# A change to a kernel

A Trainium2 kernel in Tile. Each change is traced through the code before it is run; then its result is given, and at the end why.

## The inputs

From the reference program:

~~~python
D_MODEL = 2048
BATCH = 1
SEQ = 256
DEPTH = 2
N_MIXERS = 2
N_MLSTM = (DEPTH + 1) // 2
N_FOX = DEPTH // 2
MLSTM_HEADS = 4
MLSTM_DQK = D_MODEL // (2 * MLSTM_HEADS)
MLSTM_DV = D_MODEL // MLSTM_HEADS
MLSTM_QK = MLSTM_HEADS * MLSTM_DQK
MLSTM_V = MLSTM_HEADS * MLSTM_DV
MLSTM_IN = 2 * MLSTM_QK + 2 * MLSTM_V + 2 * MLSTM_HEADS
MLSTM_CHUNK = 64
GATE_SOFTCAP = 15.0
FOX_HEAD_DIM = 128
FOX_HEADS = D_MODEL // FOX_HEAD_DIM
FOX_IN = 3 * D_MODEL + FOX_HEADS
Q_BLOCK = 128
FFN_MULT = 256
D_FF = ((8 * D_MODEL + 3 * FFN_MULT - 1) // (3 * FFN_MULT)) * FFN_MULT
EPS = 1e-6
kernel_name = "hybrid_mlstm_fox_adaln_trunk"
_drawn_inputs = setup_inputs
def setup_inputs(seed: int = 0) -> dict:
    key = jax.random.key(seed)
    ks = jax.random.split(key, 20)
    f32 = jnp.float32
    nrm = lambda k, shape, s: jax.random.normal(k, shape, f32) * s
    x = nrm(ks[0], (BATCH, SEQ, D_MODEL), 1.0)
    c = nrm(ks[1], (BATCH, D_MODEL), 1.0)
    ada_w = nrm(ks[2], (DEPTH, D_MODEL, 6 * D_MODEL), 0.5 * D_MODEL ** -0.5)
    ada_b = nrm(ks[3], (DEPTH, 6 * D_MODEL), 0.02)
    norm_mix_w = 1.0 + nrm(ks[4], (DEPTH, D_MODEL), 0.05)
    norm_ffn_w = 1.0 + nrm(ks[5], (DEPTH, D_MODEL), 0.05)
    mlstm_w_in = nrm(ks[6], (N_MLSTM, D_MODEL, MLSTM_IN), D_MODEL ** -0.5)
    b_i = nrm(ks[7], (N_MLSTM, MLSTM_HEADS), 0.1)
    b_f = jnp.linspace(3.0, 6.0, MLSTM_HEADS, dtype=f32)[None, :] + nrm(ks[8], (N_MLSTM, MLSTM_HEADS), 0.1)
    mlstm_b_gates = jnp.concatenate([b_i, b_f], axis=-1)
    mlstm_norm_w = 1.0 + nrm(ks[9], (N_MLSTM, MLSTM_V), 0.05)
    mlstm_w_out = nrm(ks[10], (N_MLSTM, MLSTM_V, D_MODEL), MLSTM_V ** -0.5)
    fox_w_in = nrm(ks[11], (N_FOX, D_MODEL, FOX_IN), D_MODEL ** -0.5)
    fox_b_f = 4.0 + nrm(ks[12], (N_FOX, FOX_HEADS), 0.5)
    fox_w_out = nrm(ks[13], (N_FOX, D_MODEL, D_MODEL), D_MODEL ** -0.5)
    ffn_w_gate_up = nrm(ks[14], (DEPTH, D_MODEL, 2 * D_FF), D_MODEL ** -0.5)
    ffn_w_down = nrm(ks[15], (DEPTH, D_FF, D_MODEL), D_FF ** -0.5)
    final_norm_w = 1.0 + nrm(ks[16], (D_MODEL,), 0.05)
    return {"x": x, "c": c, "ada_w": ada_w, "ada_b": ada_b,
            "norm_mix_w": norm_mix_w, "norm_ffn_w": norm_ffn_w,
            "mlstm_w_in": mlstm_w_in, "mlstm_b_gates": mlstm_b_gates,
            "mlstm_norm_w": mlstm_norm_w, "mlstm_w_out": mlstm_w_out,
            "fox_w_in": fox_w_in, "fox_b_f": fox_b_f, "fox_w_out": fox_w_out,
            "ffn_w_gate_up": ffn_w_gate_up, "ffn_w_down": ffn_w_down,
            "final_norm_w": final_norm_w}
def setup_inputs(seed=0):
    import zlib
    import numpy as np
    out = dict(_drawn_inputs(seed))
    spreads = {}
    factors = {'norm_mix_w': 3.048, 'mlstm_norm_w': 6.476, 'fox_b_f': 82.288}
    for name, (base, spread) in spreads.items():
        noise = np.random.default_rng([zlib.crc32(name.encode()), seed]).standard_normal(out[name].shape)
        drawn = base * np.exp(spread * noise) if base else spread * noise
        out[name] = __import__('jax').numpy.asarray(drawn.astype(out[name].dtype))
    for name, factor in factors.items():
        out[name] = (out[name] * factor).astype(out[name].dtype)
    return out
~~~

## The kernel

This version passes the check below. Parts that the changes do not touch are left out, as marked.

~~~python
from contextlib import ExitStack
from itertools import chain
import concourse.bass as bass
import concourse.tile as tile
from concourse import mybir
from concourse._compat import with_exitstack
from concourse.masks import make_identity
F32 = mybir.dt.float32
F32R = mybir.dt.float32r
BF16 = mybir.dt.bfloat16
AF = mybir.ActivationFunctionType
ALU = mybir.AluOpType
AX = mybir.AxisListType
ET = mybir.EngineType
P = 128
T = 256
D = 2048
KT = D // P
DFF = 5632
EPS = 1e-6
X_CUTS = ((0, 4), (4, 8), (8, 12), (12, 15), (15, 16))
NEG = -1e30
QN = (6, 9)
CFG = dict(first=4, pace=(1.0, 1.0, 1.0), n2=4, lr=(0.9, 0.9, 0.95, 1.0, 1.15), sr=0.95, nsplit=11,
    r0=(0.75, 0.7, 0.8, 0.5), fr=0.66, r1=(0.3, 0.3, 0.3, 0.3))
@with_exitstack
def kernel_body(
    ctx: ExitStack,
    tc: tile.TileContext,
    x, c, ada_w, params, w_in, w_gates, b_gates, w_out,
    fox_in, fox_gates, fox_b, fox_out, gate_up, down, final_norm_w, out,
):
    nc = tc.nc
    const = ctx.enter_context(tc.tile_pool(name="const", bufs=1))
    slots = ctx.enter_context(tc.tile_pool(name="slots", bufs=16))
    rawp = ctx.enter_context(tc.tile_pool(name="rawp", bufs=5))
    splitp = ctx.enter_context(tc.tile_pool(name="splitp", bufs=4))
    tmp = ctx.enter_context(tc.tile_pool(name="tmp", bufs=4))
    att = ctx.enter_context(tc.tile_pool(name="att", bufs=1))
    psum = ctx.enter_context(tc.tile_pool(name="psum", bufs=6, space=bass.MemoryType.PSUM))
    aux = ctx.enter_context(tc.tile_pool(name="aux", bufs=2, space=bass.MemoryType.PSUM))
    dram = ctx.enter_context(tc.tile_pool(name="dram", bufs=4, space=bass.MemoryType.DRAM))
    n_name = [0]
    def nm(s):
        n_name[0] += 1
        return f"{s}_{n_name[0]}"
    def slot(dt=F32):
        return slots.tile([P, 1024], dt, tag="slot", name=nm("slot"))
    def bank():
        return psum.tile([P, 512], F32, tag="mm", name=nm("mm"))
    def abank():
        return aux.tile([P, 512], F32, tag="aux", name=nm("aux"))
    def t512():
        return tmp.tile([P, 512], F32, tag="t512", name=nm("t512"))
    def t256():
        return t512()[:, :T]
    def small(shape, tag, dt=F32, bufs=2):
        return att.tile(shape, dt, tag=tag, name=nm(tag), bufs=bufs)
    ident = const.tile([P, P], F32, name="ident")
    make_identity(nc, ident)
    identb = const.tile([P, P], BF16, name="identb")
    make_identity(nc, identb)
    ones = const.tile([P, P], F32, name="ones")
    nc.gpsimd.memset(ones, 1.0)
    eps_t = const.tile([P, 1], F32, name="eps_t")
    nc.gpsimd.memset(eps_t, EPS)
    sel = const.tile([96, 16], BF16, name="sel")
    nc.gpsimd.memset(sel, 0.0)
# ... lines 69 to 73 left out
    mask = const.tile([P, P], BF16, name="mask")
    nc.gpsimd.memset(mask, 0.0)
    nc.gpsimd.affine_select(
        out=mask, in_=mask, pattern=[[-1, P]], compare_op=ALU.is_ge,
        fill=NEG, base=0, channel_multiplier=1,
    )
    crow = slot()[:1, :]
    crow2 = slot()[:1, :]
    nc.scalar.dma_start(crow, c[:, :1024])
    nc.scalar.dma_start(crow2, c[:, 1024:])
    prm = const.tile([P, 272], F32, name="prm")
    bg_m = const.tile([64, 1], F32, name="bg_m")
    nc.vector.memset(bg_m, 0.0)
    nc.gpsimd.dma_start(bg_m[0:4, :], b_gates[0, 0:4][:, None])
    nc.gpsimd.dma_start(bg_m[32:36, :], b_gates[0, 4:8][:, None])
    bg_f = const.tile([16, 1], F32, name="bg_f")
    nc.gpsimd.dma_start(bg_f, fox_b[0][:, None])
    mods = [const.tile([P, 96], F32, name=f"mods{i}") for i in range(2)]
    acc = [const.tile([P, 96], F32, name=f"acc{i}") for i in range(2)]
    g_raw = const.tile([P, KT, 8], F32, name="g_raw")
    junk0 = const.tile([P, 1], F32, name="junk0")
    R = const.tile([P, T], F32, name="R")
    X = const.tile([P, 2, D], F32, name="X")
    xs = [slot().rearrange("p (k t) -> p k t", t=T) for _ in range(4)]
    xT = [xs[k // 4][:, k % 4, :] for k in range(KT)]
    hT = const.tile([P, KT, 2 * T], F32R, name="hT")
    start_order = ctx.enter_context(ExitStack())
    start_order.enter_context(tc.manual_schedule(engines={ET.PE, ET.DVE, ET.Activation, ET.SP}))
    for i, (k0, k1) in enumerate(X_CUTS):
        nc.sync.dma_start(xs[k0 // 4][:, k0 % 4 : (k1 - 1) % 4 + 1, :], x[:, k0:k1, :])
        if i == 1:
            nc.sync.dma_start(prm, params)
    nc.gpsimd.dma_start(g_raw, w_gates)
    cs = const.tile([P, D], F32, name="cs")
    nc.vector.memset(junk0, 0.0)
    nc.scalar.activation(junk0, junk0, AF.Silu)
    cps = []
    for i, row in enumerate((crow, crow2)):
        for j in range(2):
            ps = bank()
            nc.tensor.matmul(
                ps, ones[:1, :P], row[:, 512 * j : 512 * (j + 1)], start=True, stop=True
            )
            cps.append(ps)
    def squares(i, eng):
        k0, k1 = X_CUTS[i]
        src = xs[k0 // 4][:, k0 % 4 : (k1 - 1) % 4 + 1, :].rearrange("p k t -> p (k t)")
        s = slot()[:, : (k1 - k0) * T]
        if eng is nc.scalar:
            nc.scalar.square(s, src)
        else:
            nc.vector.tensor_tensor(s, src, src, op=ALU.mult)
        return s
    def cond(i):
        nc.scalar.activation(cs[:, 512 * i : 512 * (i + 1)], cps[i], AF.Silu)
    sq = squares(0, nc.vector)
    s1 = squares(1, nc.scalar)
    cond(0)
    nc.vector.tensor_tensor(sq, sq, s1, op=ALU.add)
    s2 = squares(2, nc.scalar)
    cond(1)
    nc.vector.tensor_tensor(sq, sq, s2, op=ALU.add)
    s3 = squares(3, nc.scalar)
    s_end = squares(4, nc.scalar)
    cond(2)
    nc.vector.tensor_tensor(sq[:, : 3 * T], sq[:, : 3 * T], s3, op=ALU.add)
    cond(3)
    nw_mix = [prm[:, 0:16], prm[:, 16:32]]
    nw_ffn = [prm[:, 32:48], prm[:, 48:64]]
    nw_hs = prm[:, 64:80]
    adb = [prm[:, 80:176], prm[:, 176:272]]
    SH1, SC1, G1, SH2, SC2, G2 = range(6)
    for layer in range(2):
        for vec, nw in ((SC1, nw_mix), (SC2, nw_ffn)):
            b = adb[layer][:, 16 * vec : 16 * vec + 16]
            nc.vector.scalar_tensor_tensor(
                out=b, in0=b, scalar=1.0, in1=nw[layer], op0=ALU.add, op1=ALU.mult
            )
    def set_mods(layer, vec, k0, n):
        j = slice(16 * vec + k0, 16 * vec + k0 + n)
        m, a, b = mods[layer][:, j], acc[layer][:, j], adb[layer][:, j]
        if vec in (SC1, SC2):
            nw = (nw_mix if vec == SC1 else nw_ffn)[layer][:, k0 : k0 + n]
            if n == 1:
                nc.vector.scalar_tensor_tensor(
                    out=m, in0=a, scalar=nw, in1=b, op0=ALU.mult, op1=ALU.add
                )
                return
            nc.vector.tensor_tensor(m, a, nw, op=ALU.mult)
            a = m
        nc.vector.tensor_tensor(m, a, b, op=ALU.add)
    def ada_tile(layer, vec, k):
        j = 16 * vec + k
        raw = rawp.tile([P, D], F32, tag="raw", name=nm("ada"))
        nc.sync.dma_start(raw, ada_w[layer, j])
        nc.vector.scalar_tensor_tensor(
            out=raw, in0=raw, scalar=1.0, in1=cs, op0=ALU.mult, op1=ALU.mult,
            accum_out=acc[layer][:, j : j + 1],
        )
    background = []
    credit = [0.0]
    done = set()
    def want(layer, *vecs, halves=(0, 1)):
        for q in (q for h in halves for q in (2 * h, 2 * h + 1)):
            for v in vecs:
                background.extend((layer, v, k) for k in range(4 * q, 4 * q + 4))
    pending = []
    def grow_all():
        while pending:
            grow(*pending.pop(0))
    def bg(n):
        credit[0] += n
        while credit[0] >= 1.0 and background:
            credit[0] -= 1.0
            layer, v, k = background.pop(0)
            ada_tile(layer, v, k)
            if k % 4 == 3:
                set_mods(layer, v, k - 3, 4)
                done.add((layer, v, k // 4))
                if v in (G1, G2) and all((layer, v, q) in done for q in range(4)):
                    pending.append((layer, v))
        credit[0] = min(credit[0], 1.0)
    def need(layer, v, q):
        while (layer, v, q) not in done:
            assert background
            bg(1.0)
    steps = []
    later = []
    def settle(n=0):
        while len(later) > n:
            later.pop(0)()
    def drain(n=None):
        if steps:
            settle()
        for _ in range(len(steps) if n is None else min(n, len(steps))):
            steps.pop(0)()
    def tick(n, adv=1):
        drain(adv)
        grow_all()
        bg(n)
    def fetch(w, k0, nk, c0):
        raw = rawp.tile([P, nk, 512], F32, tag="raw", name=nm("raw"))
        nc.sync.dma_start(raw, w[c0 // 512, k0 // 4, :, k0 % 4 : k0 % 4 + nk, :])
        return raw
    def split(raw, j, aside=False):
        if aside:
            hi, lo = (slot(F32R).rearrange("p (k c) -> p k c", c=512) for _ in range(2))
        else:
            hi = splitp.tile([P, 2, 512], F32R, tag="hi", name=nm("hi"))
            lo = splitp.tile([P, 2, 512], F32R, tag="lo", name=nm("lo"))
        nc.scalar.copy(hi, raw[:, j : j + 2, :])
        nc.vector.tensor_tensor(lo, raw[:, j : j + 2, :], hi.bitcast(F32), op=ALU.subtract)
        return [(hi[:, i, :], lo[:, i, :]) for i in range(2)]
    def load_w(w, k0, nk, c0):
        raw = fetch(w, k0, nk, c0)
        return [p for j in range(0, nk, 2) for p in split(raw, j)]
    def mm_b(ps, hi, lo, rhs, first, last):
        def big():
            nc.tensor.matmul(ps, hi, rhs, start=first, stop=last, skip_group_check=True)
        def little():
            nc.tensor.matmul(
                ps[:, T:], lo, rhs[:, :T], start=False, stop=False, skip_group_check=True
            )
        if last:
# ... lines 238 to 242 left out
    def mm_t(ps, hi, lo, act, t, first, last):
        a = act[:, t * P : (t + 1) * P]
        b = act[:, T + t * P : T + (t + 1) * P]
        nc.tensor.matmul(ps, a, hi, start=first, stop=False, skip_group_check=True)
        nc.tensor.matmul(ps, a, lo, start=False, stop=False, skip_group_check=True)
        nc.tensor.matmul(ps, b, hi, start=False, stop=last, skip_group_check=True)
    def mm_a(ps, hi, lo, act, first, last):
        for t in range(2):
            mm_t(ps[t], hi, lo, act, t, first, last)
    def group_b(w, nk, c0, act, evac, bgn, adv=1):
        banks = [bank() for _ in range(4)]
        for k in range(0, nk, 4):
            ws = load_w(w, k, 4, c0)
            for m in range(4):
                cols = slice(m * P, (m + 1) * P)
                for j, (hi, lo) in enumerate(ws):
                    mm_b(
                        banks[m], hi[:, cols], lo[:, cols], act(k + j), k + j == 0, k + j == nk - 1
# ... lines 261 to 265 left out
    def flush():
        while late:
            late.pop(0)()
    def group_a(
        w, c0, act, bgn, adv=1, ka=0, kb=KT, row0=0, seed=None, banks=None, before=None, each=None
    ):
        begun = banks is not None or seed is not None
        if banks is None:
            banks = [bank() for _ in range(2)]
        if seed is not None:
            for t in range(2):
                nc.scalar.copy(banks[t], seed[:, t, :])
        for k in range(ka, kb, 4):
            if before:
                before(k)
            ws = load_w(w, row0 + k, 4, c0)
            flush()
            if each:
                each(k)
            for j, (hi, lo) in enumerate(ws):
                mm_a(banks, hi, lo, act(k + j), not begun and k + j == ka, k + j == kb - 1)
            tick(bgn, adv)
        return banks
    def copy_a(dst, banks):
        for t in range(2):
            nc.scalar.copy(dst[:, t, :], banks[t])
    def turned(src, i):
        ps = abank()
        for j in range(2):
            for t in range(2):
                nc.tensor.transpose(
                    ps[:, j * T + t * P : j * T + (t + 1) * P],
                    src[:, t, (2 * i + j) * P : (2 * i + j + 1) * P], ident,
                )
        return ps.rearrange("p (k t) -> p k t", t=T)
    def total(ps, out, scale=None):
        b = t256()
        nc.scalar.activation(b, ps[:, T:], AF.Copy, scale=1.0 if scale is None else scale)
        if scale is None:
            nc.vector.tensor_tensor(out, ps[:, :T], b, op=ALU.add)
        else:
            nc.vector.scalar_tensor_tensor(
                out=out, in0=ps[:, :T], scalar=scale, in1=b, op0=ALU.mult, op1=ALU.add
            )
    def split_act(src, dst):
        nc.scalar.copy(dst[:, :T], src)
        nc.vector.tensor_tensor(dst[:, T:], src, dst[:, :T].bitcast(F32), op=ALU.subtract)
    def rstd_from(ss, scale):
        r = small([P, 2], "rstd")[:, : ss.shape[1]]
        nc.scalar.activation(r, ss, AF.Sqrt, bias=eps_t, scale=scale)
        nc.vector.reciprocal(r, r)
        return r
    def ready_sqrt(src):
        junk = small([P, 1], "warm")
        nc.scalar.square(junk, src)
        nc.scalar.activation(junk, junk, AF.Sqrt)
    def norm_tile(k, layer, sc, sh):
        a = mods[layer][:, 16 * sc + k : 16 * sc + k + 1]
        b = mods[layer][:, 16 * sh + k : 16 * sh + k + 1]
        t1 = t256()
        nc.vector.scalar_tensor_tensor(
            out=t1, in0=xT[k], scalar=a, in1=R, op0=ALU.mult, op1=ALU.mult
        )
        dst = hT[:, k, :]
        nc.scalar.activation(dst[:, :T], t1, AF.Identity, bias=b)
        nc.vector.scalar_tensor_tensor(
            out=dst[:, T:], in0=t1, scalar=b, in1=dst[:, :T].bitcast(F32),
            op0=ALU.add, op1=ALU.subtract,
        )
    def h_act(k):
        return hT[:, k, :]
    rows = {}
    def grow(layer, vec):
        ps = abank()
        cols = mods[layer][:, 16 * vec : 16 * vec + 16]
        nc.tensor.transpose(ps[:16, :P], cols, ident)
        g = t512()[:16, :P]
        nc.scalar.copy(g, ps[:16, :P])
        flat = dram.tile([16, P], F32, tag="row", name=nm("row"))
        nc.gpsimd.dma_start(flat, g)
        if (layer, vec) == (1, G2):
            dst = [cs]
        else:
            dst = [slot() for _ in range(2)]
        src = flat.rearrange("a b -> (a b)")
        n = D // len(dst)
        for i, d in enumerate(dst):
            nc.gpsimd.dma_start(d, src[n * i : n * (i + 1)][None, :].to_broadcast([P, n]))
        rows[layer, vec] = [
            d[:, 512 * i : 512 * (i + 1)] for d in dst for i in range(n // 512)
        ]
    class Residual:
        def __init__(self, layer, g, last):
            for q in range(4):
                need(layer, g, q)
            grow_all()
            self.G, self.last = rows[layer, g], last
            if last:
                self.ss = small([P, 2, 4], "ss")
        def __call__(self, i, t, ps, squared=True):
            m = t512()
            cols = X[:, t, 512 * i : 512 * (i + 1)]
            nc.vector.tensor_tensor(m, ps, self.G[i], op=ALU.mult)
            nc.vector.tensor_tensor(cols, cols, m, op=ALU.add)
            if self.last and squared:
                self.square(i, t)
        def square(self, i, t):
            nc.scalar.activation(
                t512(), X[:, t, 512 * i : 512 * (i + 1)], AF.Square,
                accum_out=self.ss[:, t, i : i + 1],
            )
        def both(self, i, banks):
            for t in range(2):
                self(i, t, banks[t])
        def before_last(self):
            part = small([P, 2], "part")
            nc.vector.tensor_reduce(
                out=part, in_=self.ss[:, :, 0:3], axis=AX.X, op=ALU.add
            )
            self.bias = small([P, 2], "sbias")
            nc.vector.tensor_scalar(self.bias, part, 1.0 / D, EPS, op0=ALU.mult, op1=ALU.add)
        def rstd(self, t):
            r = small([P, 1], "rstd1")
            nc.scalar.activation(
                r, self.ss[:, t, 3:4], AF.Sqrt, bias=self.bias[:, t : t + 1], scale=1.0 / D
            )
            nc.vector.reciprocal(r, r)
            return r
    class Norm:
        def __init__(self, res, layer, sc, sh):
            self.res, self.layer, self.sc, self.sh = res, layer, sc, sh
            self.r, self.x, self.ps, self.f = {}, {}, {}, {}
        def rstd(self, t):
            self.r[t] = self.res.rstd(t)
        def scale(self, t, q, eng=None):
            if q % 2 == 0:
                self.x[t, q // 2] = slot()
            dst = self.x[t, q // 2][:, 512 * (q % 2) : 512 * (q % 2) + 512]
            src = X[:, t, 512 * q : 512 * (q + 1)]
            if q % 2 == 0:
                nc.vector.tensor_scalar(dst, src, self.r[t], None, op0=ALU.mult)
            else:
                nc.scalar.activation(dst, src, AF.Copy, scale=self.r[t])
        def turn(self, t, q, n=1):
            src = self.x[t, q // 2][:, 512 * (q % 2) : 512 * (q % 2) + 512]
            self.ps[t, q] = []
            for _ in range(n):
                ps = abank()
                for j in range(4):
                    cols = slice(j * P, (j + 1) * P)
                    nc.tensor.transpose(ps[:, cols], src[:, cols], ident)
                self.ps[t, q].append(ps)
        def one(self, dst, ps, q, j, eng):
            k = 4 * q + j
            m = mods[self.layer]
            a = m[:, 16 * self.sc + k : 16 * self.sc + k + 1]
            b = m[:, 16 * self.sh + k : 16 * self.sh + k + 1]
            src = ps[:, j * P : (j + 1) * P]
            if eng is nc.scalar:
                nc.scalar.activation(dst, src, AF.Identity, scale=a, bias=b)
            else:
                nc.vector.tensor_scalar(dst, src, a, b, op0=ALU.mult, op1=ALU.add)
        def high(self, t, q):
            need(self.layer, self.sc, q)
            need(self.layer, self.sh, q)
            self.f[t, q] = f = t512().rearrange("p (k t) -> p k t", t=P)
            for j in range(4):
                self.one(hT[:, 4 * q + j, t * P : (t + 1) * P], self.ps[t, q][0], q, j, nc.scalar)
                self.one(f[:, j, :], self.ps[t, q][1], q, j, nc.vector)
        def low(self, t, q):
            hi = hT[:, 4 * q : 4 * q + 4, t * P : (t + 1) * P]
            lo = hT[:, 4 * q : 4 * q + 4, T + t * P : T + (t + 1) * P]
            nc.vector.tensor_tensor(lo, self.f[t, q], hi.bitcast(F32), op=ALU.subtract)
        def affine(self, t, q):
            need(self.layer, self.sc, q)
            need(self.layer, self.sh, q)
            self.f[t, q] = f = t512().rearrange("p (k t) -> p k t", t=P)
            for j in range(4):
                self.one(
                    f[:, j, :], self.ps[t, q][0], q, j, nc.scalar if q % 2 == 0 else nc.vector
                )
            nc.scalar.copy(hT[:, 4 * q : 4 * q + 4, t * P : (t + 1) * P], f)
            self.low(t, q)
        def rest(self, t, q):
            self.turn(t, q)
            self.affine(t, q)
    def bridge(w, row0, nk, c0, act, res, i, norm, w2, heads, rate=0.0):
        tb = [bank() for _ in range(2)]
        for k in range(0, nk - 8, 4):
# ... lines 455 to 465 left out
        def last(t, *js):
            for j in js:
                mm_t(tb[t], *tail[j], act(nk - 8 + j), t, False, j == 7)
        hb = {c: [bank() for _ in range(2)] for c in heads[:2]}
        def begin(t, n):
            ps = hb[heads[n]][t]
            for j, (hi, lo) in enumerate(head[n]):
                a = h_act(j)[:, t * P : (t + 1) * P]
                nc.tensor.matmul(ps, a, hi, start=j == 0, stop=False, skip_group_check=True)
                nc.tensor.matmul(ps, a, lo, start=False, stop=False, skip_group_check=True)
            for j, (hi, lo) in enumerate(head[n]):
                b = h_act(j)[:, T + t * P : T + (t + 1) * P]
                nc.tensor.matmul(ps, b, hi, start=False, stop=False, skip_group_check=True)
# ... lines 479 to 511 left out
    def carry_on(w2, hb, norm, rate):
        todo = [(0, 2), (1, 2), (0, 3), (1, 3)]
        def each(k):
            if todo:
                norm.rest(*todo.pop(0))
            if todo:
                norm.scale(*todo[0])
        for k in (4, 8):
            for n, (c, banks) in enumerate(hb.items()):
                group_a(w2, c, h_act, rate, ka=k, kb=k + 4, banks=banks, each=each if n < 2 else None)
    def scratch(n):
        tiles = []
        def get():
            if not tiles:
                sl = slot()
                tiles.extend(sl[:n, T * i : T * (i + 1)] for i in range(4))
            return tiles.pop(0)
        return get
    def log_sigmoid(xv, new):
        e, u = new(), new()
        nc.scalar.activation(e, xv, AF.Abs)
        nc.scalar.activation(e, e, AF.Exp, scale=-1.0)
        nc.vector.tensor_scalar(u, e, 1.0, None, op0=ALU.add)
        nc.vector.scalar_tensor_tensor(
            out=e, in0=u, scalar=-1.0, in1=e, op0=ALU.add, op1=ALU.subtract
        )
        nc.scalar.activation(u, u, AF.Ln)
# ... lines 539 to 543 left out
    def split3(u, n, new):
        u3 = att.tile([96, T], BF16, tag="u3", name=nm("u3"), bufs=1)
# ... lines 546 to 549 left out
        nc.vector.tensor_copy(p, u)
        nc.scalar.copy(u3[0:n, :], p)
        nc.vector.tensor_tensor(r, u, p, op=ALU.subtract)
        nc.vector.tensor_copy(p2, r)
        nc.scalar.copy(u3[32 : 32 + n, :], p2)
        nc.vector.tensor_tensor(r, r, p2, op=ALU.subtract)
        nc.scalar.copy(u3[64 : 64 + n, :], r)
        return u3
    def gate_weights(raw, pieces):
        ws = []
        for k in range(0, KT, 8):
            g = slot(F32R).rearrange("p (k c) -> p k c", c=P)
            nc.gpsimd.memset(g.bitcast(F32), 0.0)
            s = 0
            for at, m in pieces:
                src = raw[:, k : k + 8, s : s + m]
                hi = g[:, :, at : at + m]
                nc.scalar.copy(hi, src)
                nc.vector.tensor_tensor(
                    g[:, :, 64 + at : 64 + at + m], src, hi.bitcast(F32), op=ALU.subtract
                )
                s += m
            for j in range(8):
                ws.append(g[:, j, :])
        return ws
    def gate_rows(gw, n, new):
        ps = bank()
        for k in range(KT):
            nc.tensor.matmul(ps, gw[k], h_act(k), start=k == 0, stop=k == KT - 1)
        g = new()[:n, :]
        b = new()[:n, :]
        nc.scalar.copy(b, ps[64 : 64 + n, :T])
        nc.vector.tensor_tensor(b, ps[:n, T:], b, op=ALU.add)
        nc.vector.tensor_tensor(g, ps[:n, :T], b, op=ALU.add)
        return g
    causal = ((0, P), (T, 2 * T))
    def logits(u3, h, ps, stop):
        nc.tensor.matmul(
            ps.rearrange("p (t s) -> p t s", t=2), sel[:, h : h + 1].to_broadcast([96, P]),
            u3[:, None, :].to_broadcast([96, 2, T]),
            start=True, stop=False, skip_group_check=True,
        )
        nc.tensor.matmul(
            ps.rearrange("p (b s) -> p b s", b=4)[:, 0::3, :], identb,
            mask[:, None, :].to_broadcast([P, 2, P]),
            start=False, stop=stop, skip_group_check=True,
        )
    packed = ((0, P), (P, 3 * P))
    def x_block(t, j):
        ps = abank()
        for i in range(4):
            nc.tensor.transpose(
                ps[:, i * P : (i + 1) * P], xT[4 * j + i][:, t * P : (t + 1) * P], ident
            )
        nc.scalar.copy(X[:, t, 512 * j : 512 * (j + 1)], ps)
    ready_sqrt(eps_t)
    x_block(0, 0)
    ssb = bank()
    parts = [sq[:, T * i : T * (i + 1)] for i in range(4)] + [s_end]
    for t in range(2):
        for i, src in enumerate(parts):
            nc.tensor.matmul(
                ssb[:, t : t + 1], src[:, t * P : (t + 1) * P], ones[:, :1],
                start=i == 0, stop=i == len(parts) - 1,
            )
    r0 = small([P, 2], "rstd")
    nc.scalar.activation(r0, ssb[:, :2], AF.Sqrt, bias=eps_t, scale=1.0 / D)
    x_block(1, 0)
    def row_scale():
        nc.vector.reciprocal(r0, r0)
        dg = t256().rearrange("p (t c) -> p t c", t=2)
        nc.vector.tensor_tensor(
            dg, ident[:, None, :].to_broadcast([P, 2, P]), r0[:, :, None].to_broadcast([P, 2, P]),
            op=ALU.mult,
        )
        ps = bank()
        nc.tensor.matmul(ps[:, :T], ones, dg, start=True, stop=True)
        nc.scalar.copy(R, ps[:, :T])
        for t in range(2):
            x_block(t, 1)
    w = w_in
    COLS = [2048 + 512 * i for i in range(8)] + [0, 1024, 512, 1536]
    SP = [None] * 12
    FIRST, N2 = CFG["first"], CFG["n2"]
    full = {}
    def norm_full(k):
        a = mods[0][:, 16 * SC1 + k : 16 * SC1 + k + 1]
        b = mods[0][:, 16 * SH1 + k : 16 * SH1 + k + 1]
        t1 = t256()
        nc.vector.scalar_tensor_tensor(
            out=t1, in0=xT[k], scalar=a, in1=R, op0=ALU.mult, op1=ALU.mult
        )
        full[k] = f = t256()
        nc.scalar.activation(f, t1, AF.Identity, bias=b)
        split_act(f, hT[:, k, :])
    def early():
        for k in range(KT):
            for vec in (SC1, SH1):
                ada_tile(0, vec, k)
                if k == 0 and vec == SC1:
                    row_scale()
                set_mods(0, vec, k, 1)
                if vec == SC1:
                    yield
            if k < 4:
                norm_full(k)
            else:
                norm_tile(k, 0, SC1, SH1)
            at[0] = k + 1
            yield
    at = [0]
    gen = early()
    def upto(k):
        while at[0] < k:
            next(gen)
    owe = [0.0]
    def pace(n):
        owe[0] += n
        while owe[0] >= 1.0:
            owe[0] -= 1.0
            next(gen, None)
    vbanks = [[bank(), bank()] if i < 3 else [abank(), abank()] for i in range(FIRST)]
    for k in range(4):
        upto(k + 1)
        for i in range(0, FIRST, 2):
            raw = slot()
            for h in range(2):
                nc.sync.dma_start(
                    raw[:, 512 * h : 512 * (h + 1)], w[COLS[i + h] // 512, 0, :, k, :]
                )
            for h in range(2):
                for t in range(2):
                    nc.tensor.matmul(
                        vbanks[i + h][t], full[k][:, t * P : (t + 1) * P],
                        raw[:, 512 * h : 512 * (h + 1)], start=k == 0, stop=k == 3,
                    )
    start_order.close()
    for t in range(2):
        for j in (2, 3):
            steps.append(lambda t=t, j=j: x_block(t, j))
    def keep(i, banks, func=AF.Copy):
        if SP[i] is None:
            SP[i] = slot().rearrange("p (t c) -> p t c", t=2)
        for t in range(2):
            nc.scalar.activation(SP[i][:, t, :], banks[t], func)
    for i in range(FIRST):
        later.append(lambda i=i: keep(i, vbanks[i]))
    def unit(i, ka, kb, rate, func=AF.Copy, adv=1):
        if len(later) > 2:
            settle(2)
        banks = [bank() for _ in range(2)]
        seeded = SP[i] is not None
        if seeded:
            for t in range(2):
                nc.scalar.copy(banks[t], SP[i][:, t, :])
        for k in range(ka, kb, 4):
            upto(k + 4)
            ws = load_w(w, k, 4, COLS[i])
            settle(1)
            for j, (hi, lo) in enumerate(ws):
                mm_a(banks, hi, lo, h_act(k + j), not seeded and k + j == ka, k + j == kb - 1)
            if at[0] < KT:
                if ka == 4:
                    drain(1)
                pace(rate)
            else:
                tick(rate, adv)
        later.append(lambda: keep(i, banks, func))
    PACE = CFG["pace"]
    settle(2)
    for i in range(FIRST, 12):
        unit(i, 0, 4, PACE[0])
    for i in range(12):
        unit(i, 4, 8, PACE[1])
    for i in range(N2):
        unit(i, 8, 12, PACE[2])
    upto(KT)
    start = [12 if i < N2 else 8 for i in range(12)]
    LR = CFG["lr"]
    want(0, G1)
    want(0, SC2, SH2, halves=(0,))
    gw = gate_weights(g_raw, [(0, 4), (32, 4)])
    unit(0, start[0], KT, LR[0])
    new64, new = scratch(64), scratch(4)
    g = gate_rows(gw, 64, new64)
    nc.scalar.activation(g, g, AF.Identity, bias=bg_m)
    nc.scalar.activation(g, g, AF.Tanh, scale=1.0 / 15.0)
    li = new()
    nc.vector.tensor_scalar(li, g[0:4, :], 15.0, None, op0=ALU.mult)
    fp = new()
    nc.scalar.activation(fp, g[32:36, :], AF.Copy, scale=15.0)
    lf = log_sigmoid(fp, new)
    cb, one = new(), new()
    nc.gpsimd.memset(one, 1.0)
    nc.vector.tensor_tensor_scan(
        out=cb, data0=one, data1=lf, initial=0.0, op0=ALU.mult, op1=ALU.add
    )
    nc.vector.tensor_tensor(li, li, cb, op=ALU.subtract)
    M = new()
# ... lines 749 to 752 left out
    nc.gpsimd.memset(negs, 0.0)
    nc.vector.tensor_scalar(negs[0:4, :], M, -1.0, None, op0=ALU.mult)
    nc.vector.tensor_tensor(cb, cb, M, op=ALU.add)
    nc.scalar.activation(negs[32:36, :], cb, AF.Copy, scale=-1.0)
    u3 = split3(li, 4, new)
    negT = small([P, 2, 64], "negT", bufs=1)
    em = small([P, 2, 4], "em", bufs=1)
    def gate_cols():
        ps = abank()
        for t in range(2):
            nc.tensor.transpose(
                ps[:, 64 * t : 64 * t + 64], negs[:, t * P : (t + 1) * P], ident[:64, :64]
            )
        nc.vector.tensor_copy(negT, ps[:, :128].rearrange("p (t c) -> p t c", t=2))
        nc.scalar.activation(em, negT[:, :, 32:36], AF.Exp)
    y = [None] * 8
    def act_tile(lst, k):
        return lst[k // 2][:, k % 2, :]
    def new_act():
        return slot(F32R).rearrange("p (k t) -> p k t", t=2 * T)
    def weights_t(W, WT):
        ps = abank()
        for i in range(3):
            cols = slice(i * P, (i + 1) * P)
            nc.tensor.transpose(ps[:, cols], W[:, cols], ident)
        nc.scalar.copy(WT, ps[:, : 3 * P])
    def mlstm_head(hd, q, k):
        st = {}
        def scores():
            U = abank()
            logits(u3, hd, U, True)
            buf = slot()
            W = buf[:, : 3 * P]
# ... lines 786 to 791 left out
            S = abank()
# ... lines 793 to 813 left out
        def flip():
            weights_t(st["W"], st["WT"])
        def mix():
# ... lines 817 to 821 left out
            for t in range(2):
                H = abank()
# ... lines 824 to 862 left out
    def interleave(*lists):
        return [f for fs in zip(*lists) for f in fs]
    def keep_t(c0, bgn, scale=None, adv=1, layer_w=0):
        if layer_w == 0:
            i = COLS.index(c0)
# ... lines 868 to 870 left out
            def flip():
                for i in range(2):
                    nc.scalar.copy(o[:, 2 * i : 2 * i + 2, :], turned(sp, i))
# ... lines 874 to 899 left out
    def project_out(wo, res, bgn, adv, upto, norm, w2, heads):
        act = lambda k: act_tile(y, k)
        for i in range(3):
            res.both(i, group_a(
                wo, 512 * i, act, bgn, adv, before=lambda k: drain() if k >= upto else None
            ))
        return bridge(wo, 0, KT, 1536, act, res, 3, norm, w2, heads)
# ... lines 907 to 909 left out
    def pair(t):
        return t.rearrange("p (t c) -> p t c", t=2)
    def ffn(layer, begun, norm, rates, nsplit=0, srate=0.0, nxt=None):
# ... lines 913 to 915 left out
        part = {}
# ... lines 917 to 923 left out
        for n, c0 in enumerate(cols[:nsplit]):
# ... lines 925 to 939 left out
        rate = rates[0]
        def column(c0):
            seed = part.pop(c0, None)
            banks = begun.pop(c0, None)
            ka = 12 if banks else 8 if seed is not None else 0
            return group_a(wgu, c0, h_act, rate, ka=ka, seed=seed, banks=banks)
# ... lines 946 to 955 left out
            def flip(i):
                acts[first + i] = dst = new_act()
                ps = turned(sg, i)
                nc.scalar.copy(dst[:, :, :T], ps)
                nc.vector.tensor_tensor(
                    dst[:, :, T:], ps, dst[:, :, :T].bitcast(F32), op=ALU.subtract
                )
# ... lines 963 to 979 left out
    def to_fox(wd, row0, nk, act, res):
        nonlocal norm
        norm = Norm(res, 1, SC1, SH1)
        return bridge(wd, row0, nk, 1536, act, res, 3, norm, fox_in, [2 * D + 512 * i for i in range(3)])
# ... lines 984 to 991 left out
    def fox_head(hd, q, k):
        st = {}
        def scores():
            S = abank()
# ... lines 996 to 1004 left out
            W = buf[:, : 3 * P]
# ... lines 1006 to 1021 left out
        def flip():
            weights_t(st["W"], st["WT"])
        def mix():
            v, WT = vals[hd // 4][:, :, hd % 4 * P : (hd % 4 + 1) * P], st["WT"]
            if hd % 2 == 0:
                y[hd // 2] = new_act()
            O = abank()
            nc.tensor.matmul(
                O[:, :T], v[:, 0, :], WT[:, :T], start=True, stop=False, skip_group_check=True
            )
            nc.tensor.matmul(
                O[:, P:T], v[:, 1, :], WT[:, T:], start=False, stop=True, skip_group_check=True
            )
            split_act(O[:, :T], act_tile(y, hd))
        return [scores, flip, mix]
    def keep_v(banks):
        v = pair(slot())
        copy_a(v, banks)
        return v
    FR = CFG["fr"]
# ... lines 1042 to 1048 left out
    nc.scalar.activation(g, g, AF.Identity, bias=bg_f)
# ... lines 1050 to 1052 left out
    nc.vector.tensor_tensor_scan(
        out=cum, data0=one, data1=lf, initial=0.0, op0=ALU.mult, op1=ALU.add
    )
    nc.vector.tensor_scalar(cum, cum, -1.0, None, op0=ALU.mult)
    u3 = split3(cum, 16, new)
    for i in range(4):
# ... lines 1059 to 1064 left out
        drain()
        steps.extend(interleave(*[
            fox_head(4 * i + j, q[:, j, :], k[:, j, :]) for j in range(4)
        ]))
    res = Residual(1, G1, True)
    norm = Norm(res, 1, SC2, SH2)
    begun = project_out(fox_out, res, FR, 2, 12, norm, gate_up[1], [0, DFF, 512])
    def finish(wd, row0, nk, act, res):
        fw = [slot() for _ in range(2)]
        for i in range(2):
            nc.sync.dma_start(
                fw[i],
                final_norm_w[1024 * i : 1024 * (i + 1)][None, :].to_broadcast([P, 1024]),
            )
        fo = [[slot() for _ in range(2)] for _ in range(2)]
        def cut(buf, i):
            return buf[i // 2][:, 512 * (i % 2) : 512 * (i % 2) + 512]
        banks = [bank() for _ in range(2)]
        for k in range(0, nk - 8, 4):
            ws = load_w(wd, row0 + k, 4, 1536)
            for t in range(2):
                nc.vector.tensor_tensor(
                    cut(fo[t], k // 4), X[:, t, 128 * k : 128 * k + 512], cut(fw, k // 4),
                    op=ALU.mult,
                )
            for j, (hi, lo) in enumerate(ws):
                mm_a(banks, hi, lo, act(k + j), k + j == 0, False)
        ready_sqrt(eps_t)
        res.before_last()
        pairs = []
        for k in (nk - 8, nk - 4):
            pairs.extend((p, k + j) for j, p in enumerate(load_w(wd, row0 + k, 4, 1536)))
        for t in range(2):
            for (hi, lo), k in pairs:
                mm_t(banks[t], hi, lo, act(k), t, False, k == nk - 1)
            res(3, t, banks[t])
            r = res.rstd(t)
            for j in range(2):
                for c in range(2):
                    o = cut(fo[t], 2 * j + c)
                    if j + c == 2:
                        nc.vector.scalar_tensor_tensor(
                            out=o, in0=X[:, t, 1536:], scalar=r, in1=cut(fw, 3),
                            op0=ALU.mult, op1=ALU.mult,
                        )
                    elif c == 0:
                        nc.scalar.activation(o, o, AF.Copy, scale=r)
                    else:
                        nc.vector.tensor_scalar(o, o, r, None, op0=ALU.mult)
                nc.sync.dma_start(
                    out[0, t * P : (t + 1) * P, 1024 * j : 1024 * (j + 1)], fo[t][j]
                )
    ffn(1, begun, norm, CFG["r1"], nxt=finish)
_OUTS = [((1, 256, 2048), 'float32')]
def _laid_out(inputs):
    import numpy as np
    a = {k: np.asarray(v) for k, v in inputs.items()}
    def tiles(w):
        k, n = w.shape
        return w.reshape(k // 512, 4, P, n // 512, 512).transpose(3, 0, 2, 1, 4)
    def columns(v):
        return v.reshape(-1, P).T
    def gates(w):
        return w[:, 6144:].reshape(KT, P, -1).transpose(1, 0, 2)
    w_in, fox = a["mlstm_w_in"][0], a["fox_w_in"][0]
    return {
        "x": a["x"][0].reshape(T, KT, P).transpose(2, 1, 0),
        "c": a["c"],
        "ada_w": a["ada_w"].transpose(0, 2, 1).reshape(2, 96, P, D),
        "params": np.concatenate(
            [columns(a[n]) for n in ("norm_mix_w", "norm_ffn_w", "mlstm_norm_w", "ada_b")], axis=1
        ),
        "w_in": tiles(w_in[:, :6144]),
        "w_gates": gates(w_in),
        "b_gates": a["mlstm_b_gates"],
        "w_out": tiles(a["mlstm_w_out"][0]),
        "fox_in": tiles(fox[:, :6144]),
        "fox_gates": gates(fox),
        "fox_b": a["fox_b_f"],
        "fox_out": tiles(a["fox_w_out"][0]),
        "gate_up": np.stack([tiles(w) for w in a["ffn_w_gate_up"]]),
        "down": np.stack([tiles(w) for w in a["ffn_w_down"]]),
        "final_norm_w": a["final_norm_w"],
    }
def kernel(**inputs):
    import numpy as _np
    import concourse.bacc as _bacc
    import concourse.tile as _tile
# ... lines 1153 to 1156 left out
    for name, a in _laid_out(inputs).items():
        a = _np.ascontiguousarray(a)
        arrays[f"in_{name}_dram"] = a
        args.append(nc.dram_tensor(f"in_{name}_dram", a.shape, _mybir.dt.from_np(a.dtype), kind="ExternalInput").ap())
    for i, (shape, dtype) in enumerate(_OUTS):
        dt = _mybir.dt.from_np(_np.dtype(dtype))
        args.append(nc.dram_tensor(f"out_{i}_dram", shape, dt, kind="ExternalOutput").ap())
    with _tile.TileContext(nc) as tc:
        kernel_body(tc, *args)
    r = _run(nc, [arrays], core_ids=[0])
    got = tuple(r.results[0][f"out_{i}_dram"] for i in range(len(_OUTS)))
    return got[0]
~~~

## The check

Each version is built for the chip and then run in the instruction-level simulator with its race detector on. The run must end, and the outputs must be finite and agree with the reference within bounds. A version can fail by a data race, a semaphore race, a deadlock, NaN or inf, wrong values, a read of memory that it has not written, or a refusal by the build. The simulator fills memory that was never written with NaN and refuses most reads of bytes that still belong to an earlier tile. Tile gives a tile its slot at its first write; tiles of one tag take their slots in the order in which the code first writes them, while other ready work may be reordered; a deadlock over slots is found when the kernel is built. The race detector takes semaphore waits and drains, with what follows from them, as order. Queue order serves between TensorE's matmuls and transposes, except in the row-tile case below; on another engine it does not order a compute instruction's write after an earlier compute instruction's read, whatever the distance. It also counts as data races, when nothing orders them, two engines on one PSUM bank and 32-partition quadrant, reads included; two matmuls from different row tiles of one tiling mode into one bank and quadrant; and two Pool instructions in which different Q7 cores both read or both write the same 16 partitions, the cores being counted from each operand's start partition. A wait on an engine's compute instruction covers its earlier compute instructions. Most reads of SBUF or PSUM bytes last written under another tensor's name are refused, padding included.

## Change 1, to the kernel above

~~~diff
--- before.py
+++ after.py
@@ -18,7 +18,7 @@
 KT = D // P
 DFF = 5632
 EPS = 1e-6
-X_CUTS = ((0, 4), (4, 8), (8, 12), (12, 15), (15, 16))
+X_CUTS = ((0, 0, 1024), (0, 1024, 2048), (1, 0, 1024), (1, 1024, 1536), (1, 1536, 2048))
 NEG = -1e30
 QN = (6, 9)
 CFG = dict(first=4, pace=(1.0, 1.0, 1.0), n2=4, lr=(0.9, 0.9, 0.95, 1.0, 1.15), sr=0.95, nsplit=11,
@@ -92,20 +92,19 @@
     acc = [const.tile([P, 96], F32, name=f"acc{i}") for i in range(2)]
     g_raw = const.tile([P, KT, 8], F32, name="g_raw")
     junk0 = const.tile([P, 1], F32, name="junk0")
-    R = const.tile([P, T], F32, name="R")
+    ss0 = const.tile([P, 2, 4], F32, name="ss0")
     X = const.tile([P, 2, D], F32, name="X")
-    xs = [slot().rearrange("p (k t) -> p k t", t=T) for _ in range(4)]
-    xT = [xs[k // 4][:, k % 4, :] for k in range(KT)]
     hT = const.tile([P, KT, 2 * T], F32R, name="hT")
     start_order = ctx.enter_context(ExitStack())
     start_order.enter_context(tc.manual_schedule(engines={ET.PE, ET.DVE, ET.Activation, ET.SP}))
-    for i, (k0, k1) in enumerate(X_CUTS):
-        nc.sync.dma_start(xs[k0 // 4][:, k0 % 4 : (k1 - 1) % 4 + 1, :], x[:, k0:k1, :])
+    for i, (t, c0, c1) in enumerate(X_CUTS):
+        nc.sync.dma_start(X[:, t, c0:c1], x[:, t, c0:c1])
         if i == 1:
             nc.sync.dma_start(prm, params)
     nc.gpsimd.dma_start(g_raw, w_gates)
     cs = const.tile([P, D], F32, name="cs")
     nc.vector.memset(junk0, 0.0)
+    nc.vector.memset(ss0, 0.0)
     nc.scalar.activation(junk0, junk0, AF.Silu)
     cps = []
     for i, row in enumerate((crow, crow2)):
@@ -115,28 +114,27 @@
                 ps, ones[:1, :P], row[:, 512 * j : 512 * (j + 1)], start=True, stop=True
             )
             cps.append(ps)
-    def squares(i, eng):
-        k0, k1 = X_CUTS[i]
-        src = xs[k0 // 4][:, k0 % 4 : (k1 - 1) % 4 + 1, :].rearrange("p k t -> p (k t)")
-        s = slot()[:, : (k1 - k0) * T]
+    def square0(i, eng):
+        t, c0, c1 = X_CUTS[i]
+        src = X[:, t, c0:c1]
+        junk = slot()[:, : c1 - c0]
+        col = ss0[:, t, i - 2 * t : i - 2 * t + 1]
         if eng is nc.scalar:
-            nc.scalar.square(s, src)
+            nc.scalar.activation(junk, src, AF.Square, accum_out=col)
         else:
-            nc.vector.tensor_tensor(s, src, src, op=ALU.mult)
-        return s
+            nc.vector.scalar_tensor_tensor(
+                out=junk, in0=src, scalar=1.0, in1=src, op0=ALU.mult, op1=ALU.mult, accum_out=col
+            )
     def cond(i):
         nc.scalar.activation(cs[:, 512 * i : 512 * (i + 1)], cps[i], AF.Silu)
-    sq = squares(0, nc.vector)
-    s1 = squares(1, nc.scalar)
+    square0(0, nc.vector)
     cond(0)
-    nc.vector.tensor_tensor(sq, sq, s1, op=ALU.add)
-    s2 = squares(2, nc.scalar)
+    square0(1, nc.scalar)
     cond(1)
-    nc.vector.tensor_tensor(sq, sq, s2, op=ALU.add)
-    s3 = squares(3, nc.scalar)
-    s_end = squares(4, nc.scalar)
+    square0(2, nc.vector)
+    square0(3, nc.scalar)
     cond(2)
-    nc.vector.tensor_tensor(sq[:, : 3 * T], sq[:, : 3 * T], s3, op=ALU.add)
+    square0(4, nc.scalar)
     cond(3)
     nw_mix = [prm[:, 0:16], prm[:, 16:32]]
     nw_ffn = [prm[:, 32:48], prm[:, 48:64]]
@@ -155,12 +153,13 @@
         if vec in (SC1, SC2):
             nw = (nw_mix if vec == SC1 else nw_ffn)[layer][:, k0 : k0 + n]
             if n == 1:
-                nc.vector.scalar_tensor_tensor(
-                    out=m, in0=a, scalar=nw, in1=b, op0=ALU.mult, op1=ALU.add
-                )
+                nc.scalar.activation(m, a, AF.Identity, bias=b, scale=nw)
                 return
             nc.vector.tensor_tensor(m, a, nw, op=ALU.mult)
             a = m
+        elif n == 1:
+            nc.scalar.activation(m, a, AF.Identity, bias=b)
+            return
         nc.vector.tensor_tensor(m, a, b, op=ALU.add)
     def ada_tile(layer, vec, k):
         j = 16 * vec + k
@@ -323,9 +322,7 @@
         a = mods[layer][:, 16 * sc + k : 16 * sc + k + 1]
         b = mods[layer][:, 16 * sh + k : 16 * sh + k + 1]
         t1 = t256()
-        nc.vector.scalar_tensor_tensor(
-            out=t1, in0=xT[k], scalar=a, in1=R, op0=ALU.mult, op1=ALU.mult
-        )
+        nc.scalar.activation(t1, xT[k // 4][:, k % 4, :], AF.Copy, scale=a)
         dst = hT[:, k, :]
         nc.scalar.activation(dst[:, :T], t1, AF.Identity, bias=b)
         nc.vector.scalar_tensor_tensor(
@@ -595,38 +592,21 @@
             start=False, stop=stop, skip_group_check=True,
         )
     packed = ((0, P), (P, 3 * P))
-    def x_block(t, j):
-        ps = abank()
-        for i in range(4):
-            nc.tensor.transpose(
-                ps[:, i * P : (i + 1) * P], xT[4 * j + i][:, t * P : (t + 1) * P], ident
-            )
-        nc.scalar.copy(X[:, t, 512 * j : 512 * (j + 1)], ps)
     ready_sqrt(eps_t)
-    x_block(0, 0)
-    ssb = bank()
-    parts = [sq[:, T * i : T * (i + 1)] for i in range(4)] + [s_end]
-    for t in range(2):
-        for i, src in enumerate(parts):
-            nc.tensor.matmul(
-                ssb[:, t : t + 1], src[:, t * P : (t + 1) * P], ones[:, :1],
-                start=i == 0, stop=i == len(parts) - 1,
-            )
-    r0 = small([P, 2], "rstd")
-    nc.scalar.activation(r0, ssb[:, :2], AF.Sqrt, bias=eps_t, scale=1.0 / D)
-    x_block(1, 0)
-    def row_scale():
-        nc.vector.reciprocal(r0, r0)
-        dg = t256().rearrange("p (t c) -> p t c", t=2)
-        nc.vector.tensor_tensor(
-            dg, ident[:, None, :].to_broadcast([P, 2, P]), r0[:, :, None].to_broadcast([P, 2, P]),
-            op=ALU.mult,
-        )
-        ps = bank()
-        nc.tensor.matmul(ps[:, :T], ones, dg, start=True, stop=True)
-        nc.scalar.copy(R, ps[:, :T])
+    tot = small([P, 2], "part")
+    nc.vector.tensor_reduce(out=tot, in_=ss0, axis=AX.X, op=ALU.add)
+    r0 = rstd_from(tot, 1.0 / D)
+    xT = {}
+    def x_quad(q):
+        xn = slot().rearrange("p (t c) -> p t c", t=2)
         for t in range(2):
-            x_block(t, 1)
+            nc.scalar.activation(
+                xn[:, t, :], X[:, t, 512 * q : 512 * (q + 1)], AF.Copy, scale=r0[:, t : t + 1]
+            )
+        xT[q] = slot().rearrange("p (k t) -> p k t", t=T)
+        for i in range(2):
+            nc.scalar.copy(xT[q][:, 2 * i : 2 * i + 2, :], turned(xn, i))
+    x_quad(0)
     w = w_in
     COLS = [2048 + 512 * i for i in range(8)] + [0, 1024, 512, 1536]
     SP = [None] * 12
@@ -635,19 +615,16 @@
     def norm_full(k):
         a = mods[0][:, 16 * SC1 + k : 16 * SC1 + k + 1]
         b = mods[0][:, 16 * SH1 + k : 16 * SH1 + k + 1]
-        t1 = t256()
-        nc.vector.scalar_tensor_tensor(
-            out=t1, in0=xT[k], scalar=a, in1=R, op0=ALU.mult, op1=ALU.mult
-        )
         full[k] = f = t256()
-        nc.scalar.activation(f, t1, AF.Identity, bias=b)
+        nc.scalar.activation(f, xT[0][:, k, :], AF.Identity, bias=b, scale=a)
         split_act(f, hT[:, k, :])
     def early():
         for k in range(KT):
+            if k and k % 4 == 0:
+                settle()
+                x_quad(k // 4)
             for vec in (SC1, SH1):
                 ada_tile(0, vec, k)
-                if k == 0 and vec == SC1:
-                    row_scale()
                 set_mods(0, vec, k, 1)
                 if vec == SC1:
                     yield
@@ -684,9 +661,6 @@
                         raw[:, 512 * h : 512 * (h + 1)], start=k == 0, stop=k == 3,
                     )
     start_order.close()
-    for t in range(2):
-        for j in (2, 3):
-            steps.append(lambda t=t, j=j: x_block(t, j))
     def keep(i, banks, func=AF.Copy):
         if SP[i] is None:
             SP[i] = slot().rearrange("p (t c) -> p t c", t=2)
@@ -1128,7 +1102,7 @@
         return w[:, 6144:].reshape(KT, P, -1).transpose(1, 0, 2)
     w_in, fox = a["mlstm_w_in"][0], a["fox_w_in"][0]
     return {
-        "x": a["x"][0].reshape(T, KT, P).transpose(2, 1, 0),
+        "x": a["x"][0].reshape(2, P, D).transpose(1, 0, 2),
         "c": a["c"],
         "ada_w": a["ada_w"].transpose(0, 2, 1).reshape(2, 96, P, D),
         "params": np.concatenate(
~~~

### Trace

1. The hunks, in order.
 - `X_CUTS` becomes (t, c0, c1) triples.
 - `R`, `xs` and the list `xT` go; `ss0` [128,2,4] arrives; `x` is loaded by DMA straight into `X`; `ss0` gets a DVE memset.
 - `squares` becomes `square0`, which uses a junk slot and `accum_out` into a column of `ss0`. The order of squares and `cond` changes.
 - `set_mods` with n == 1 moves to ScalarE.
 - `norm_tile` reads `xT[k // 4][:, k % 4, :]` and scales it on ScalarE.
 - `x_block`, `ssb`, `row_scale` and `R` go. A `tensor_reduce`, `rstd_from` and `x_quad` come, using tags "part", "rstd", "slot" and "aux".
 - `norm_full` and `early` change; `early` calls `settle()` and `x_quad` at k = 4, 8, 12.
 - The `x_block` steps after `start_order.close()` go.
 - The host layout of `x` becomes [128,2,2048].

2. Layout. `reshape(2, P, D).transpose(1, 0, 2)` puts token t*128+p at partition p, half t. The five cuts cover t=0 columns 0–2048 in two pieces, and t=1 as 0–1024, 1024–1536, 1536–2048. Every byte of `X` is written once. `finish` stores `X`-derived rows to `out[0, t * P : (t + 1) * P, ...]`, which is the same mapping. `Residual` later adds to `X` in place, where the old `x_block` had placed the same values.

3. Are all `ss0` columns right? `col` index is i - 2t: i=0,1 give t=0 columns 0,1; i=2,3,4 give t=1 columns 0,1,2. Columns (0,2), (0,3) and (1,3) stay at the memset zero, and the memset precedes the squares in the code, so Tile orders each later writer after it. Does `accum_out` overwrite or add? Either yields the same sum here, since the columns start at zero. The reduce over X of [128,2,4] gives `tot` [128,2]: exactly the sum of squares per token.

4. `rstd_from(tot, 1.0 / D)` computes Sqrt(tot/2048 + eps) and its reciprocal, [128,2]. Tag "part" has another user, `before_last`, with the same shape and two buffers, far later. `r0` must live until the last `x_quad` read; "rstd" has two buffers, and a reuse would wait for that read. The printed code shows no later read of `r0` beyond `x_quad(3)`, so a later tile does not wait on something issued behind it.

5. `x_quad(q)`: `xn` is a slot seen as [128,2,512]. ScalarE writes `xn[:, t, :]` as X columns 512q to 512q+512, scaled per token by `r0[:, t : t + 1]`. Token is the partition here, so the [P,1] scale is per row as required. `turned(xn, i)` reads columns (2i+j)*128, so i=1, j=1 ends at 512. The bank viewed "p (k t)" with t=256 is [128,2,256], copied into `xT[q][:, 2 * i : 2 * i + 2, :]`. Feature k = 4q+2i+j lands at index k % 4. Both xT halves are written before `norm_full` or `norm_tile` reads them.

6. Arithmetic of the norm. Old t1 was x*a*R. Now xT already carries r0, `norm_tile` multiplies by a, then adds b for the high part, and DVE forms (t1+b)-hi. `norm_full` makes a*xT+b in one ACTIVATE. For k < 4, `xT[0]` is right; for the rest `xT[k // 4]` exists because `early` builds it when k is 4, 8, 12, before that k's `norm_tile`. The values agree. `norm_tile` is defined earlier than `xT = {}`, but it is a closure and runs only afterwards.

7. `set_mods`, n == 1. SC1: Identity(nw*a + b), with b already (ada_b+1)*nw from the start block: unchanged. SH1: a+b. The Trainium skill's ScalarE page allows scale and bias as [128,1] pointer operands. `acc` is written by DVE and read by ScalarE, and the result is read by ScalarE as a pointer and by DVE as `scalar=b`. Could a pointer scalar be stale on the same engine? Tile's per-instruction tracking covers these as read-after-write, so waits are emitted.

8. Aux banks: could `x_quad` deadlock? There are two. `x_quad(0)` uses both for its two `turned` calls, each emptied by a ScalarE copy issued right after. `vbanks[3]` then takes both, holding them until `keep(3)`. At the first pace in `unit(4, 0, 4)`, at[0] is 4, so `early` enters k=4. The four keeps were queued; `settle(2)` ran 0 and 1; `settle(1)` in the unit ran 2, leaving `keep(3)`. The new `settle()` runs it before `x_quad(1)` asks for a bank. Without that line the two transposes would wait on copies issued behind them; the line closes it. In the start loop, `upto(k + 1)` stops at at[0]=4, so k=4 never runs inside it. k=8 and k=12 find aux free of any long holder.

9. Does that `settle()` disturb the mm banks? In `unit`, the current unit's keep is appended only after its loop, so it is not taken early. In `unit(i, 4, 8)` the seed copy precedes `upto(8)`; at most two pending keeps plus the current pair is six banks. `settle` only frees sooner. SP[i] was stored before it is read as a seed. Removing the `x_block` steps makes `drain(1)` empty, yet `settle(2)` and `settle(1)` remain.

10. Slots, 16. Before the loop: crow, crow2, five junk, xn, xT[0] make 9; eight `raw` tiles make 17. The last `raw` takes crow's slot, whose final reader is an early TensorE matmul. Main phase: 12 SP tiles, one xn and one xT, with a second xT at the crossover at most: 15. `gate_weights` adds two after `upto(KT)`, when xn is dead: 12+2+xT[3]=15. The old version held four xs through the start, so demand fell there.

11. Manual order on PE, DVE, Activation and SP. ACT: squares and `cond`, Sqrt, xn, then copies. PE: `cps`, transposes, then `vbanks`. DVE: reduce and reciprocal, then `ada_tile`. Each waits only on work earlier in the code. `cps` banks are freed by `cond(0..3)` before `vbanks` uses six. t512 has fewer tiles per k than before (no t1, no dg).

12. Left-out lines (bridge, keep_t, mlstm_head and others) might name `R` or the old `xT` list, but the verdict does not rest on them. The printed readers of `xT` are all converted, and no printed line still uses `R`, `xs` or `sq`.

13. Forecast. No race is found: every moved access is under Tile's tracking, and the layout, sums and indices agree with the old arithmetic. The riskiest new access is `x_quad(1)` taking aux banks that `vbanks[3]` still holds; `settle()` directly before it in `early` closes it. The version should pass.

Verdict before the run: it passes the check (chance of passing: 88 in 100).

### Result

The version passed the check.

## Why change 1 passed

A near version deadlocked:

~~~text
DeadlockException: Deadlock detected!
Tile u3_1676_9215 (needed by I-9216, InstMemset from kernel.py::543) is waiting for a slot of tag 'u3' of pool 'att' (bufs=1); all of that tag's slots are held by u3_288_1553.
Tile aux_59_356 (needed by I-357, InstMatmult from kernel.py::295) is waiting for a slot of tag 'aux' of pool 'aux' (bufs=2); all of that tag's slots are held by aux_25_200, aux_26_201.
Tile mm_81_462 (needed by I-477, InstMatmult from kernel.py::245) is waiting for a slot of tag 'mm' of pool 'psum' (bufs=6); all of that tag's slots are held by mm_49_313, mm_50_314, mm_62_372, mm_63_373, mm_72_419, mm_73_420.
[cut]
~~~

From that version to this one:

~~~diff
--- before.py
+++ after.py
@@ -622,4 +622,5 @@
         for k in range(KT):
             if k and k % 4 == 0:
+                settle()
                 x_quad(k // 4)
             for vec in (SC1, SH1):
~~~

The version passed. The fragile place is the aux pool, two banks, at the first `next(gen)` for k = 4. `vbanks[3]` takes both aux banks, and `settle(2)` then `settle(1)` leave exactly `keep(3)` queued when `unit(4, 0, 4)` calls `pace(rate)`. `early` then runs `settle()`, which issues that copy before `x_quad(1)` asks for a bank.

The near version lacks only that line. Counting `nm` calls in the code gives `vbanks[3]` = aux_25 and aux_26, and aux_59 = the first `turned` bank of `x_quad(1)`, as the message says.

Why the later copy cannot go ahead is likely this, from the code and the rule that slots of one tag are first written in code order: `xT[1]` (slot_58) precedes `SP[3]` (slot_69). `SP[3]` waits its turn behind `xT[1]`, which needs the transposes, which need aux_25 and aux_26, which only `keep(3)` releases. The message does not print the slot link.

The mm holders count out as units 4, 5 and 6, with mm_81 for unit 7; they and u3 are stuck behind this.

On a chip. No chip run of this version is shown, and a pass in the simulator leaves that open.

The trace in hindsight. Step 8 decided it and found the line.

False in step 8: "the two transposes would wait"; `turned` issues four per bank, so eight over two banks.

False in step 11: "t512 has fewer tiles per k than before (no t1"; `norm_tile` still takes `t1 = t256()`, so only k < 4 drops, from two tiles to one, besides `dg`.

Step 8 also left out the slot order between `xT[1]` and `SP[3]`. Step 10's "takes crow's slot" is a guess.

The pass settles, in the simulator only, the left-out-line doubt in step 12.

To carry over. When a change adds a bank request inside a generator that other code paces, list which queued copies still hold that pool's banks at each resume. Check that those copies are issued, with their own destination slots, before the new request.
